# A change to a kernel

A Trainium2 kernel in raw Bass. Each change is traced through the code before it is run; then its result is given, and at the end why.

## The inputs

From the reference program:

~~~python
D_MODEL = 1024
BATCH = 1
SEQ = 256
DEPTH = 2
HEAD_DIM = 64
MIX_HALF = D_MODEL // 2
SGU_GROUPS = 4
SGU_WIDTH = MIX_HALF
SGU_GROUP_DIM = SGU_WIDTH // SGU_GROUPS
CHUNK = 128
DIFF_HEADS = MIX_HALF // (2 * HEAD_DIM)
DIFF_QK = DIFF_HEADS * 2 * HEAD_DIM
DIFF_V = DIFF_HEADS * 2 * HEAD_DIM
Q_BLOCK = 128
DIL_PAIRS = ((128, 1), (512, 4), (2048, 16))
DIL_GROUPS = len(DIL_PAIRS)
DIL_HEADS = MIX_HALF // HEAD_DIM
DIL_WIDTH = DIL_HEADS * HEAD_DIM
WIN_BLOCK = 128
CONV_WIDTH = MIX_HALF
CONV_K = 31
EVEN_IN = 2 * SGU_WIDTH + 2 * DIFF_QK + DIFF_V
ODD_IN = 2 * DIL_GROUPS * DIL_WIDTH + DIL_WIDTH + 2 * CONV_WIDTH
MIX_OUT = SGU_WIDTH + DIFF_V
N_EVEN = (DEPTH + 1) // 2
N_ODD = DEPTH // 2
N_EXPERTS = 16
N_EXPERT_GROUPS = 4
EXPERTS_PER_GROUP = N_EXPERTS // N_EXPERT_GROUPS
TOP_K = 2
EXPERT_FF = D_MODEL // 2
RMS_EPS = 1e-6
LN_EPS = 1e-5
kernel_name = 'hybrid_sgu_diffattn_dilated_conformer_moe'
~~~

The reference program's inputs, by name, type and shape:

~~~text
x: float32 [1, 256, 1024]
c: float32 [1, 1024]
norm1_g: float32 [2, 1024]
norm2_g: float32 [2, 1024]
ada_w: float32 [2, 1024, 6144]
ada_b: float32 [2, 6144]
ev_w_in: float32 [1, 1024, 2560]
ev_w_out: float32 [1, 1024, 1024]
sgu_ln_g: float32 [1, 512]
sgu_ln_b: float32 [1, 512]
sgu_w: float32 [1, 4, 128, 128]
sgu_b: float32 [1, 4, 128]
lam_q1: float32 [1, 64]
lam_k1: float32 [1, 64]
lam_q2: float32 [1, 64]
lam_k2: float32 [1, 64]
diff_subln_g: float32 [1, 128]
od_w_in: float32 [1, 1024, 4608]
od_w_out: float32 [1, 1024, 1024]
conv_w: float32 [1, 31, 512]
conv_b: float32 [1, 512]
conv_ln_g: float32 [1, 512]
conv_ln_b: float32 [1, 512]
router_w: float32 [1024, 16]
router_b: float32 [16]
moe_w_gu: float32 [2, 16, 1024, 1024]
moe_w_down: float32 [2, 16, 512, 1024]
final_g: float32 [1024]
~~~

## The kernel

This version passes the check below. Parts that the changes do not touch are left out, as marked.

~~~python
from contextlib import ExitStack
import concourse.bass as bass
from concourse import mybir
ALU = mybir.AluOpType
ACT = mybir.ActivationFunctionType
AX = mybir.AxisListType.X
F32 = mybir.dt.float32
F32R = mybir.dt.float32r
I32 = mybir.dt.int32
P = 128
D = 1024
KC = D // P
T = 2
CAP = 128
PANELS = 4
W = 512
# ... lines 17 to 20 left out
C_C, C_NG, C_ADAB, C_CONVB, C_CLG, C_CLB = 0, 8, 40, 136, 140, 144
# ... lines 22 to 24 left out
C_ALL = C_RW + KC * 16
# ... lines 26 to 43 left out
BODY = [body_items(True), body_items(False)]
PRE_AT = [0, len(PRE[0]) + 2 * len(BODY[0])]
BODY_AT = [PRE_AT[0] + len(PRE[0]), PRE_AT[1] + len(PRE[1])]
# ... lines 47 to 49 left out
        self.slot = at % PANELS
        rnd = at // PANELS
        self.landed = 16 * (rnd + 1) if i is None else i * (16 * per // PANELS) + 16 * (rnd + 1)
        self.done = rnd + 1 if i is None else i * (per // PANELS) + rnd + 1
        self.before = rnd if i is None else i * (per // PANELS) + rnd
def pre_place(l, item):
    return Place(PRE_AT[l] + PRE[l].index(item))
# ... lines 57 to 71 left out
QUARTER = 2 * W
PARTS = 4
TURN_PER = [10, 10]
MISC_PER = [14, 10]
# ... lines 76 to 87 left out
def trunk(nc, x, cols, rows, router_b, ada_w, ev_w_in, ev_w_out, sgu_w, od_w_in, od_w_out, w_gu, w_down,
          final_g, out):
    ctx = ExitStack()
    with ctx:
        def sb(name, shape, dt=F32):
            return ctx.enter_context(nc.sbuf_tensor(name, shape, dt))
        def sem(name):
            return ctx.enter_context(nc.semaphore(name))
# ... lines 96 to 98 left out
        hT = sb("hT", [P, KC, T * P])
        gb = sb("gb", [P, 2, D])
        col = sb("col", [P, C_ALL])
# ... lines 102 to 112 left out
        bank = [ctx.enter_context(nc.psum_tensor(f"bank{b}", [P, 512], F32)) for b in range(8)]
        mixT = xh[:, :, :].rearrange("p t (a n) -> p (t a) n", n=2 * P)
        def panel(s):
            return ring[:, s, :].rearrange("p (c n) -> p c n", c=KC)
# ... lines 117 to 131 left out
        scale = lambda l, s, c: mod[:, l, 24 * s + 8 + c:24 * s + 9 + c]
# ... lines 133 to 182 left out
        conv = view(6272, 4, 256)
# ... lines 184 to 192 left out
        ysb = view(6144, 1024)
        w_hi = sb("w_hi", [P, PARTS, QUARTER], F32R)
# ... lines 195 to 200 stand in the diff
        panel_done = [sem(f"panel_done{s}") for s in range(PANELS)]
        x_in, cols_in, rows_in, rb_in, fg_in, sguw_in = (sem(n) for n in (
            "x_in", "cols_in", "rows_in", "rb_in", "fg_in", "sguw_in"))
        out_sem = sem("out_stored")
        const_step, consts, dist_i, dist_done, sguw_masked = (sem(n) for n in (
            "const_step", "consts", "dist_i", "dist_done", "sguw_masked"))
        cact_ready = sem("cact_ready")
        ada_step = sem("ada_step")
        dve_step, act_step = sem("dve_step"), sem("act_step")
        x_ready, ssq_ready, pow_done, xh_ready, xT_ready = (sem(n) for n in (
            "x_ready", "ssq_ready", "pow_done", "xh_ready", "xT_ready"))
        hT_dve, hT_act = sem("hT_dve"), sem("hT_act")
        turn_full, turn_free = sem("turn_full"), sem("turn_free")
        misc_full, misc_free = sem("misc_full"), sem("misc_free")
        fill_done = [sem("fill_done0"), sem("fill_done1")]
        fill_act = [sem("fill_act0"), sem("fill_act1")]
        fill_dve = [sem("fill_dve0"), sem("fill_dve1")]
        score_done, score_out, p_ready, a_ready, lam_part = (sem(n) for n in (
            "score_done", "score_out", "p_ready", "a_ready", "lam_part"))
        lam_exp = sem("lam_exp")
        vn_ready, sgu_mixed, aout_ready, bout_ready = (sem(n) for n in (
            "vn_ready", "sgu_mixed", "aout_ready", "bout_ready"))
        sq_ready, conv_ready, xc_ready, xn_ready, dout_ready, ediff_ready, e_ready, cout_ready = (sem(n) for n in (
            "sq_ready", "conv_ready", "xc_ready", "xn_ready", "dout_ready", "ediff_ready", "e_ready", "cout_ready"))
        conv_step = sem("conv_step")
        lg_done, lgm_ready, pr_ready, oh_ready, rank_done, flag_ready = (sem(n) for n in (
            "lg_done", "lgm_ready", "pr_ready", "oh_ready", "rank_done", "flag_ready"))
        p_built, sil_ready, act_ready, y_out, tail_full, tail_free = (sem(n) for n in (
            "p_built", "sil_ready", "act_ready", "y_out", "tail_full", "tail_free"))
        ov_in = [sem(f"over_in{l}") for l in range(2)]
        ov_pe = [sem(f"over_pe{l}") for l in range(2)]
        ov_dve = [sem(f"over_dve{l}") for l in range(2)]
        ov_act = [sem(f"over_act{l}") for l in range(2)]
# ... lines 234 to 239 stand in the diff
        diag_ready = sem("diag_ready")
        ada_v = [ada_w[l].rearrange("(c p) (s j m) -> s j p c m", p=P, s=3, m=W) for l in range(2)]
# ... lines 242 to 245 left out
        dn_v = [w_down[l].rearrange("e (c p) m -> e p c m", p=P) for l in range(2)]
        def down_panel(s):
# ... lines 248 to 259 stand in the diff
                 [("in", n, h) for n, _ in OD_ORDER for h in range(2)] + [("out", j, t) for j in range(2) for t in range(2)]]
        DVE_EMPTIES = [{"k", "vd", 0, 1}, {"a", 0, 1}]
        def emptied(l, f):
            mine = FILLS[l][f][1] in DVE_EMPTIES[l]
# ... lines 264 to 275 stand in the diff
        @block.sync
        def _(sp):
            def load(pl, dst, src, wait):
                if wait:
                    sp.wait_ge(panel_done[pl.slot], pl.before)
                sp.dma_start(dst, src).then_inc(panel_in[pl.slot], 16)
            def load_pre(l):
                offs = dict(EV_ORDER if l == 0 else OD_ORDER)
                for k, (kind, n) in enumerate(PRE[l]):
                    pl = Place(PRE_AT[l] + k)
                    if kind == "ada":
                        src = ada_v[l][n // 4, n % 4]
                    elif kind == "in":
                        src = (ev_v if l == 0 else od_v)[:, :, offs[n]:offs[n] + W]
                    else:
                        src = out_v[l][:, :, n * W:(n + 1) * W]
# ... lines 292 to 295 left out
            def load_body(l):
                with sp.Fori(0, 2) as i:
                    for k, (kind, n) in enumerate(BODY[l]):
                        pl = Place(BODY_AT[l] + k, i, len(BODY[l]))
# ... lines 300 to 305 left out
            def overflow(l):
                sp.wait_ge(flag_ready, l + 1)
                over = sp.value_load(flag[0:1, l:l + 1])
                with sp.If(over > 0):
                    end = BODY_AT[l] + 2 * len(BODY[l])
                    for at in range(end - PANELS, end):
                        sp.wait_ge(panel_done[at % PANELS], at // PANELS + 1)
                    with sp.Fori(0, 4) as g:
                        for e in range(4):
                            sp.wait_ge(ov_pe[l], g * 15 + (1 if e == 0 else 2 + 3 * e))
                            sp.dma_start(panel(0), gu_v[l][0, g * 4 + e]).then_inc(ov_in[l], 16)
                            sp.dma_start(panel(1), gu_v[l][1, g * 4 + e]).then_inc(ov_in[l], 16)
                            sp.dma_start(down_panel(2), dn_v[l][g * 4 + e]).then_inc(ov_in[l], 16)
                    sp.wait_ge(ov_pe[l], 60)
            sp.dma_start(col[:, :], cols).then_inc(cols_in, 16)
# ... lines 321 to 325 left out
        def _(pool):
# ... lines 327 to 340 left out
            for v in range(8):
                ins = pool.memset(nslope[:, 0, v:v + 1], -(2.0 ** (-2 * (v // 2 + 1))))
                if v == 0:
                    ins.then_inc(part_used, PARTS)
                last = pool.memset(nslope[:, 1, v:v + 1], -(2.0 ** -(v + 1)))
            last.then_inc(half_step, 1)
# ... lines 347 to 367 left out
                     (mv[:, 2:4], mv[:, 0:2]), (rstd, rms_t), (rstd, rms_t)]
            def root(n):
# ... lines 370 to 377 stand in the diff
        @block.tensor
        def _(pe):
            turn, misc = Turn(TURN_PER), Turn(MISC_PER)
            def take(which):
                sems = turn_free if which is turn else misc_free
                if which.n or which.i is not None:
                    pe.wait_ge(sems, which.value())
            def give(which, ins):
                ins.then_inc(turn_full if which is turn else misc_full, 1)
                which.tick()
            def transposes(blocks, which=None, rows_=P):
                which = which or turn
                b = bank[6] if which is turn else bank[7]
                take(which)
                for k, src in enumerate(blocks):
                    ins = pe.transpose(b[:, k * P:(k + 1) * P], src, ident[:, :])
                give(which, ins)
            def norm_T(ph, meanwhile=lambda: None):
                pe.wait_ge(xh_ready, 2 * (ph + 1))
                for b in range(4):
                    for k in range(4):
                        c, t = 2 * b + k // 2, k % 2
                        ins = pe.transpose(bank[b][:, k * P:(k + 1) * P], xh[:, t, c * P:(c + 1) * P], ident[:, :])
# ... lines 401 to 407 stand in the diff
                for m in range(4):
                    ins = pe.matmul(bank[7][:, m:m + 1], acc[a][:, m * P:(m + 1) * P], ones[:, 0:1],
                                    start=True, stop=True)
                give(misc, ins)
            def gate_rows(l, s):
                for h in range(2):
                    take(misc)
                    for m in range(4):
                        c = 24 * s + 16 + 4 * h + m
                        ins = pe.matmul(bank[7][:, m * P:(m + 1) * P], mod[:, l, c:c + 1].to_broadcast([P, P]),
# ... lines 418 to 447 stand in the diff
                s_, p_ = (sc, pT) if l == 0 else (sc_o, pT_o)
                todo = list(between)
                for step in ATT_SEQ:
                    if step == "F":
                        if todo:
                            for f in todo.pop(0):
# ... lines 454 to 458 left out
                    if step[0] == "S":
# ... lines 460 to 477 left out
                    else:
                        if j in (0, 2):
                            take(misc)
                            if l == 0 and j == 0:
                                pe.wait_ge(*emptied(0, 7))
                        pe.wait_ge(turn_free, at_turn[n])
# ... lines 484 to 497 left out
            def even():
# ... lines 499 to 524 left out
                pe.wait_ge(turn_free, turn.n)
# ... lines 526 to 533 left out
            def odd():
                for f in range(10):
                    fill(1, f)
                pe.wait_ge(*emptied(1, 9))
                F = lambda f: (lambda: fill(1, f))
# ... lines 539 to 557 left out
                ada = lambda j: (lambda: ada_sum(acc_odd, j % 2, pre_place(1, ("ada", j))))
                attention(1, 0, [[F(10)], [F(11)], [F(12)], [F(13)]])
                conv_sums()
                ada(8)()
                pe.wait_ge(*emptied(1, 13))
                attention(1, 1, [[conv_squares, F(14)], [conv_rows, F(15), ada(9)], [F(16)],
                                 [F(17), ada(10), ada(11)]])
                pe.wait_ge(*emptied(1, 17))
                attention(1, 2, [])
                for t in range(T):
                    pe.wait_ge(cout_ready, 1)
                    transposes([qT[0].rearrange("p a b -> p (a b)")[:, t * 512 + c * P:t * 512 + (c + 1) * P]
# ... lines 570 to 576 stand in the diff
            def route(l):
                take(misc)
                for t in range(T):
                    for c in range(KC):
                        ins = pe.matmul(bank[7][:, t * 16:(t + 1) * 16], hT[:, c, t * P:(t + 1) * P],
                                        col[:, C_RW + c * 16:C_RW + (c + 1) * 16], start=(c == 0), stop=(c == KC - 1))
# ... lines 583 to 609 left out
            def experts(l):
                with pe.Fori(0, 2) as i:
# ... lines 612 to 619 left out
                    def up(n, kind):
                        b = bank[2 * (n % 2) + (kind == "U")]
                        pl = body_place(l, (kind, n), i)
                        if n >= 2:
                            pe.wait_ge(sil_ready if kind == "G" else act_ready, i * 8 + (n0 + n - 1))
                        for q in range(4):
                            k = quarter(n, kind, q)
                            hi, lo = (w[:, k % PARTS, :].rearrange("p (c n) -> p c n", c=2) for w in (w_hi, w_lo))
# ... lines 628 to 642 left out
                    def down(n):
                        pl = body_place(l, ("D", n), i)
# ... lines 645 to 649 left out
                        for c in range(4):
                            for h in range(2):
                                ins = pe.matmul(bank[4 + h][:, :], actT[n % 2][:, c, :], w[:, c, h * W:(h + 1) * W],
                                                start=(n % 4 == 0 and c == 0), stop=(n % 4 == 3 and c == 3),
                                                skip_group_check=True)
# ... lines 655 to 694 left out
            def overflow(l):
                pe.wait_ge(flag_ready, l + 1)
                over = pe.value_load(flag[0:1, l:l + 1])
                with pe.If(over > 0):
                    pe.wait_ge(tail_free, 8 * (l + 1))
                    with pe.Fori(0, 4) as g:
# ... lines 701 to 716 left out
                        for e in range(4):
# ... lines 718 to 728 left out
                            for c in range(4):
                                for h in range(2):
                                    ins = pe.matmul(bank[4 + h][:, :], actT[0][:, c, :],
                                                    down_panel(2)[:, c, h * W:(h + 1) * W],
                                                    start=(e == 0 and c == 0), stop=(e == 3 and c == 3),
                                                    skip_group_check=True)
# ... lines 735 to 757 left out
        def _(act):
            turn = Turn(TURN_PER)
            steps = [0]
            def turn_copy(dst, n):
                act.wait_ge(turn_full, turn.value(1))
                turn.tick()
                act.activation(dst, n, ACT.Copy).then_inc(turn_free, 1)
            def norm(ph):
                if ph == 0:
                    act.wait_ge(x_in, 16)
                else:
                    act.wait_ge(x_ready, ph + 1)
                for t in range(T):
                    act.activation(xh[:, t, :], xs[:, t, :], ACT.Square, accum_out=ssq[:, t:t + 1])\
                       .then_inc(ssq_ready, 1)
                if ph == 4:
                    return
                act.wait_ge(pow_done, NORM_ROOT[ph])
                for t in range(T):
                    act.activation(xh[:, t, :], xs[:, t, :], ACT.Copy, scale=rstd[:, t:t + 1]).then_inc(xh_ready, 1)
# ... lines 778 to 787 stand in the diff
                for v, h in enumerate(heads_of(hs)):
                    slope = 2.0 ** (-2 * (h // 2 + 1)) if l == 0 else 2.0 ** -(h + 1)
                    o = s_[n % 2][:, v * nk:(v + 1) * nk]
                    ins = act.activation(o, o, ACT.Exp, scale=slope, bias=nm[:, h:h + 1], accum_out=den[:, h:h + 1])
                ins.then_inc(p_ready, 1)
            def attention(l, g, between):
                base = 6 * (g if l == 0 else g + 1)
                s_, p_ = (sc, pT) if l == 0 else (sc_o, pT_o)
                todo = list(between)
# ... lines 797 to 805 stand in the diff
                        else:
                            exps(l, n, j, s_, nm_od[:, g, 8 * t:8 * t + 8], den_od[:, g, 8 * t:8 * t + 8])
                    elif step[0] == "T":
# ... lines 809 to 817 stand in the diff
                        c = 2 * h + m
                        for k in range(2):
                            r = slice(64 * k, 64 * k + 64)
                            ins = act.activation(qz[k][r, c, :], fill_bank(2 + h)[r, m * 256:(m + 1) * 256], ACT.Copy,
                                                 scale=0.125 * 4.0 ** (c + 1))
# ... lines 823 to 836 stand in the diff
                b = fill_bank(f)
                if name == "gate":
                    ins = act.activation(sg[:, 2 * h:2 * h + 2, :], b[:, :].rearrange("p (c n) -> p c n", c=2), ACT.Sigmoid)
                elif name == "v":
                    ins = act.activation(vv[:, h, :], b[:, :], ACT.Copy)
                elif name[0] == "q":
                    for m in range(2):
                        c = 2 * h + m
                        ins = act.activation(qT[int(name[1]) % 2][:, c, :], b[:, m * 256:(m + 1) * 256], ACT.Copy,
                                             scale=qscale[:, c:c + 1])
                else:
                    ins = act.activation(kT[int(name[1]) % 2][:, 2 * h:2 * h + 2, :],
# ... lines 849 to 869 stand in the diff
            def gather_cols(gg, l, half, b, src):
                for c in range(4):
                    cc = 4 * half + c
                    ins = act.activation(hg[gg][:, cc, :], src[:, c * P:(c + 1) * P], ACT.Identity,
                                         scale=scale(l, 1, cc), bias=shift(l, 1, cc))
                return ins
            def experts(l):
                with act.Fori(0, 2) as i:
                    turn.enter(l, i)
                    n0 = 16 * l
                    def gather(gg):
                        act.wait_ge(turn_full, turn.value(1))
                        turn.tick()
                        gather_cols(gg, l, 0, None, bank[6]).then_inc(turn_free, 1)
                        act.wait_ge(turn_free, turn.value())
                        act.activation(h_hi[:, gg, 0:4, :], hg[gg][:, 0:4, :], ACT.Copy).then_inc(h_hi_act, 1)
                    def act_T(n):
                        turn_copy(actT[n % 2], bank[6][:, :].rearrange("p (c n) -> p c n", c=4))
                    def split(n, kind):
                        pl = body_place(l, (kind, n), i)
                        act.wait_ge(panel_in[pl.slot], pl.landed)
                        for q in range(4):
                            k = quarter(n, kind, q)
                            act.wait_ge(part_used, used_at(l, i, k - PARTS))
                            act.activation(w_hi[:, k % PARTS, :], raw_quarter(pl, q), ACT.Copy).then_inc(hi_ready, 1)
                    split(0, "G")
                    gather(0)
                    for n in range(8):
# ... lines 898 to 900 left out
                        act.wait_ge(part_used, used_at(l, i, quarter(n, "G", 3)))
                        if n >= 2:
                            act.wait_ge(act_ready, i * 8 + (n0 + n - 1))
                        act.activation(sil[n % 2], bank[2 * (n % 2)][:, :], ACT.Silu).then_inc(sil_ready, 1)
# ... lines 905 to 910 left out
            def overflow(l):
                act.wait_ge(flag_ready, l + 1)
                over = act.value_load(flag[0:1, l:l + 1])
                with act.If(over > 0):
                    with act.Fori(0, 4) as g:
                        for e in range(4):
                            act.wait_ge(ov_pe[l], g * 15 + (3 + 3 * e))
                            act.activation(sil[0], bank[0][:, :], ACT.Silu).then_inc(ov_act[l], 1)
# ... lines 919 to 923 left out
            act.activation(cact, col[:, C_C:C_C + 8], ACT.Silu).then_inc(cact_ready, 1)
            for l in range(2):
# ... lines 926 to 931 stand in the diff
                experts(l)
                overflow(l)
            norm(4)
# ... lines 935 to 938 left out
        def _(dve):
# ... lines 940 to 949 left out
            def ada_acc(acc, j, pl, i=None):
                a = acc[j % 2]
                dve.wait_ge(panel_in[pl.slot], pl.landed)
# ... lines 953 to 956 left out
                for c in range(1, KC):
                    v = base + c
                    dve.wait_ge(ada_step, v if i is None else i * 28 + v)
                    ins = dve.scalar_tensor_tensor(out=a, in0=w[:, c, :], scalar=cact[:, c:c + 1], in1=a,
                                                   op0=ALU.mult, op1=ALU.add)
                    ins.then_inc(*((ada_step, 1) if c < KC - 1 else (panel_done[pl.slot], 1)))
            def ada_out(l, j):
                misc_in()
                o = bass.ds(j * 4, 4)
                bias = col[:, C_ADAB:C_ADAB + 96].rearrange("p (l k) -> p l k", l=2)
                dve.tensor_tensor(mod[:, l, o], bank[7][:, 0:4], bias[:, l, o], ALU.add).then_inc(misc_free, 1)
# ... lines 968 to 971 left out
            ada = lambda j: ada_acc(acc_even, j, pre_place(0, ("ada", j)))
            def open_phase(ph):
                l, s = ph // 2, ph % 2
# ... lines 975 to 977 left out
                dve.scalar_tensor_tensor(out=m, in0=m, scalar=1.0,
                                         in1=col[:, o:o + 8], op0=ALU.add, op1=ALU.mult).then_inc(x_ready, 1)
            def distances():
                rem, away = oo[:, 0:256].bitcast(I32), oo[:, 256:512]
                for k, d in ((2, 4), (3, 16)):
                    step(dve.tensor_single_scalar(rem, idx[:, :], d - 1, ALU.bitwise_and))
                    step(dve.tensor_copy(away, rem))
                    step(dve.tensor_scalar(away, away, 1.0, BIG, ALU.min, ALU.mult))
# ... lines 986 to 991 stand in the diff
            def norm(ph):
                l, s = ph // 2, ph % 2
                if ph:
                    rstd_of(ph)
                if s == 1:
                    gates_out(1)
                dve.wait_ge(x_ready, ph + 1)
                for c in range(4):
                    dve.wait_ge(xT_ready, 4 * ph + c // 2 + 1)
# ... lines 1001 to 1006 stand in the diff
                if n >= 2 and (l == 0 or n >= 8):
                    dve.wait_ge(turn_full, at_turn_of(l, n - 2))
                o = s_[n % 2].rearrange("p (h k) -> p h k", h=nh)
                step(dve.tensor_tensor(o, bank[4 + n % 2][:, :].rearrange("p (h k) -> p h k", h=nh),
                                       dist[:, d:d + 1, 2 * P - nk:2 * P].to_broadcast([P, nh, nk]), ALU.subtract))
# ... lines 1012 to 1045 left out
            def residual(l, f, k):
# ... lines 1047 to 1049 left out
                sem_, n = emptied(l, f + k)
                dve.tensor_tensor(tmp, fill_bank(f + k)[:, :], gb[:, 0, j * W:(j + 1) * W], ALU.mult).then_inc(sem_, 1)
# ... lines 1052 to 1054 left out
            def even():
# ... lines 1056 to 1088 left out
                for h in range(2):
                    wait_fill(dve, 0, 6 + h)
                    dve.tensor_copy(vv[:, h, :], fill_bank(6 + h)[:, :]).then_inc(fill_dve[0], 1)
# ... lines 1092 to 1103 left out
                for t in range(T):
                    dve.wait_ge(sgu_mixed, t + 1)
                    dve.wait_ge(fill_act[0], 5 + t)
                    for g in range(4):
                        o = uu[:, t, g * P:(g + 1) * P]
                        ins = dve.scalar_tensor_tensor(out=o, in0=bank[4 + t][:, g * P:(g + 1) * P],
                                                       scalar=col[:, C_SGUB + g:C_SGUB + g + 1], in1=o,
# ... lines 1111 to 1116 stand in the diff
                residual(0, 10, 1)
                ada_out(0, 9)
# ... lines 1119 to 1123 left out
            def odd():
                step(dve.memset(glu[:, :, 0:TAPS - 1], 0.0))
                for h in range(2):
                    wait_fill(dve, 1, 2 + h)
                    dve.wait_ge(fill_act[1], h + 1)
                    dve.tensor_tensor(glu[:, 2 * h:2 * h + 2, TAPS - 1:TAPS - 1 + 256],
                                      fill_bank(2 + h)[:, :].rearrange("p (c n) -> p c n", c=2),
# ... lines 1131 to 1133 left out
                def taps(js):
                    for j in js:
                        for c in range(4):
                            src = glu[:, c, j:j + 256]
# ... lines 1138 to 1150 left out
                def group(g, between):
                    for j in range(6):
                        t = att_fill(1, j)[0]
                        scores(1, 6 + 6 * g + j, j, sc_o, nm_od[:, g, 8 * t:8 * t + 8], 1 + g)
                        if j == 1:
                            between[0]()
                        if j == 5:
                            between[2]()
                        if j in (3, 5):
                            tt = 0 if j == 3 else 1
                            misc_in()
                            dve.tensor_copy(og[:, g, 8 * tt:8 * tt + 8, :],
                                            bank[7][:, :].rearrange("p (h n) -> p h n", h=8)).then_inc(misc_free, 1)
                        if j == 3:
                            between[1]()
                    between[3]()
# ... lines 1167 to 1169 left out
                nothing = lambda: None
# ... lines 1171 to 1174 left out
                dve.scalar_tensor_tensor(out=conv, in0=bank[7][:, 0:256].unsqueeze(1).to_broadcast([P, 4, 256]),
                                         scalar=-1.0 / 512, in1=conv, op0=ALU.mult, op1=ALU.add).then_inc(misc_free, 1)
                dve.wait_ge(misc_free, misc.n)
                dve.tensor_copy(stat[:, 0:1], conv[:, 0, 0:1]).then_inc(xc_ready, 1)
                ada_out(1, 8)
                def conv_rms():
# ... lines 1181 to 1186 left out
                    for t in range(T):
                        ins = dve.tensor_scalar(sg[:, 0, t * P:(t + 1) * P], ident[:, :], mv[:, 2 + t:3 + t], None, ALU.mult)
                    ins.then_inc(diag_ready, 1)
                def conv_norm():
                    misc_in()
                    dve.tensor_tensor(conv, bank[7][:, 0:256].unsqueeze(1).to_broadcast([P, 4, 256]), conv, ALU.mult)\
                       .then_inc(misc_free, 1)
                    dve.wait_ge(misc_free, misc.n)
                    dve.tensor_copy(stat[:, 2:3], conv[:, 0, 0:1]).then_inc(xn_ready, 1)
                    ada_odd(9)
                    ada_out(1, 9)
# ... lines 1198 to 1204 stand in the diff
                   .then_inc(ediff_ready, 1)
                dve.wait_ge(e_ready, 1)
# ... lines 1207 to 1213 left out
                    step(dve.tensor_tensor(og[:, g], og[:, g], w_od[:, g, :].unsqueeze(2).to_broadcast([P, 16, 64]), ALU.mult))
                cc = qT[0].rearrange("p a b -> p (a b)").rearrange("p (h n) -> p h n", h=16)
# ... lines 1216 to 1221 stand in the diff
                step(dve.tensor_reduce(one, vals, AX, ALU.max))
                bc = one.unsqueeze(2).to_broadcast([P, 2, width])
# ... lines 1224 to 1227 left out
                step(dve.tensor_tensor(dst, no, bc, ALU.is_equal))
            def route(l):
# ... lines 1230 to 1232 left out
                dve.tensor_tensor(lg, logits, one2[0].unsqueeze(2).to_broadcast([P, 2, 16]), ALU.subtract)\
# ... lines 1234 to 1295 left out
            def experts(l):
                with dve.Fori(0, 2) as i:
# ... lines 1298 to 1314 left out
                    def split(n, kind, quarters=range(4)):
                        pl = body_place(l, (kind, n), i)
# ... lines 1317 to 1328 left out
                    def y_group(gg):
                        pl = body_place(l, ("D", 4 * gg + 3), i)
# ... lines 1331 to 1473 left out
~~~

## The check

Each version is built for the chip and then run in the instruction-level simulator with its race detector on. The run must end, and the outputs must be finite and agree with the reference within bounds. A version can fail by a data race, a semaphore race, a deadlock, NaN or inf, wrong values, a read of memory that it has not written, or a refusal by the build. The simulator fills memory that was never written with NaN and refuses most reads of bytes that still belong to an earlier tile.

## Change 1, to the kernel above

~~~diff
--- before.py
+++ after.py
@@ -195,6 +195,8 @@
         w_lo = sb("w_lo", [P, PARTS, QUARTER], F32R)
         h_hi = sb("h_hi", [P, 2, KC, P], F32R)
         h_lo = sb("h_lo", [P, 2, KC, P], F32R)
+        xt_hi, xt_lo = (v[:, :, :, :].rearrange("p a b c -> p (a b c)").rearrange("p (c n) -> p c n", c=KC)
+                        for v in (h_hi, h_lo))
         rb_row = sb("rb_row", [P, 16])
         fgrow = hT[:, 0:4, :].rearrange("p c n -> p (c n)")
         panel_in = [sem(f"panel_in{s}") for s in range(PANELS)]
@@ -234,6 +236,7 @@
         final_ready = sem("final_ready")
         hi_ready, lo_ready, part_used = sem("hi_ready"), sem("lo_ready"), sem("part_used")
         h_hi_act, h_hi_dve, h_ready = sem("h_hi_act"), sem("h_hi_dve"), sem("h_ready")
+        xt_hi_act, xt_hi_dve, xt_ready = sem("xt_hi_act"), sem("xt_hi_dve"), sem("xt_ready")
         pow_asked = sem("pow_asked")
         half_step = sem("half_step")
         qz_zero = sem("qz_zero")
@@ -248,12 +251,19 @@
             return ring[:, s, :].rearrange("p (c m) -> p c m", c=4)
         def quarter(n, kind, q):
             return 4 * (2 * n + (kind == "U")) + q
+        MIXER_Q, BODY_Q = [0, 4 * 7 + 128], [4 * 7, 4 * 7 + 128 + 4 * 11]
         def hi_at(l, i, k):
-            return i * 64 + (128 * l + k + 1)
+            return BODY_Q[l] + k + 1 if i is None else i * 64 + (BODY_Q[l] + k + 1)
         def used_at(l, i, k):
-            return i * 64 + (128 * l + k + 1 + PARTS)
+            return hi_at(l, i, k + PARTS)
         def lo_at(l, i, k):
-            return i * 48 + (96 * l + 3 * (k // 4) + k % 4 + 1)
+            return i * 48 + (BODY_Q[l] // 4 * 3 + 3 * (k // 4) + k % 4 + 1)
+        def mixer_hi(l, p, q):
+            return MIXER_Q[l] + 4 * p + q + 1
+        def mixer_used(l, p, q):
+            return mixer_hi(l, p, q) + PARTS
+        def mixer_lo(l, p, q):
+            return MIXER_Q[l] // 4 * 3 + 3 * p + q + 1
         def raw_quarter(pl, q):
             return ring[:, pl.slot, q * QUARTER:(q + 1) * QUARTER]
         FILLS = [[("in", n, h) for n, _ in EV_ORDER for h in range(2)] + [("out", j, t) for j in range(2) for t in range(2)],
@@ -264,12 +274,7 @@
             n = sum((FILLS[l][g][1] in DVE_EMPTIES[l]) == mine for g in range(f + 1))
             return (fill_dve if mine else fill_act)[l], n
         def wait_fill(eng, l, f):
-            kind, name, h = FILLS[l][f]
-            if h == 1:
-                pl = pre_place(l, (kind, name))
-                eng.wait_ge(panel_done[pl.slot], pl.done)
-            else:
-                eng.wait_ge(fill_done[l], f // 2 + 1)
+            eng.wait_ge(part_used, mixer_used(l, f // 2, 3))
         def fill_bank(f):
             return bank[f % 4]
         block = ctx.enter_context(nc.Block())
@@ -370,8 +375,35 @@
                 to, of = roots[n]
                 pool.wait_ge(pow_asked, n + 1)
                 pool.tensor_tensor(to, of, minus_half.to_broadcast([P, of.shape[1]]), ALU.pow).then_inc(pow_done, 1)
-            for n in range(9):
-                root(n)
+            def split_panel(l, p, quarters=range(4)):
+                pl = pre_place(l, FILLS[l][2 * p][:2])
+                for q in quarters:
+                    k = 4 * p + q
+                    pool.wait_ge(hi_ready, mixer_hi(l, p, q))
+                    ins = pool.tensor_tensor(w_lo[:, k % PARTS, :], raw_quarter(pl, q),
+                                             w_hi[:, k % PARTS, :].bitcast(F32), ALU.subtract)
+                    ins.then_inc(*((lo_ready, 1) if q < 3 else (panel_done[pl.slot], 1)))
+            root(0)
+            split_panel(0, 0)
+            split_panel(0, 1)
+            root(1)
+            split_panel(0, 2, (0, 1))
+            root(2)
+            split_panel(0, 2, (2, 3))
+            split_panel(0, 3)
+            split_panel(0, 4)
+            root(3)
+            split_panel(0, 5)
+            root(4)
+            split_panel(0, 6)
+            root(5)
+            root(6)
+            for p in range(8):
+                split_panel(1, p)
+            root(7)
+            for p in range(8, 11):
+                split_panel(1, p)
+            root(8)
             pool.wait_ge(flag_ready, 2)
             pool.dma_start(fgrow, final_g.partition_broadcast(P)).then_inc(fg_in, 16)
             root(9)
@@ -401,7 +433,8 @@
                     ins.then_inc(xT_ready, 1)
                 meanwhile()
                 pe.wait_ge(hT_dve, 4 * (ph + 1))
-                pe.wait_ge(hT_act, 4 * (ph + 1))
+                if ph % 2 == 1:
+                    pe.wait_ge(hT_act, 4 * (ph + 1))
             def ada_sum(acc, a, pl):
                 take(misc)
                 pe.wait_ge(panel_done[pl.slot], pl.done)
@@ -418,30 +451,42 @@
                                         ident[:, :], start=True, stop=True)
                     give(misc, ins)
             def fill(l, f):
-                kind, name, h = FILLS[l][f]
+                p = f // 2
+                kind, name, _ = FILLS[l][f]
                 pl = pre_place(l, (kind, name))
-                if f >= 4:
+                banks = [fill_bank(2 * p), fill_bank(2 * p + 1)]
+                tokens = kind == "out" or name in ("v", "u", "vd")
+                if f % 2 == 0 and f >= 4:
                     pe.wait_ge(*emptied(l, f - 4))
-                if h == 0:
-                    pe.wait_ge(panel_in[pl.slot], pl.landed)
-                w, b = panel(pl.slot), fill_bank(f)
-                if kind == "out":
-                    for c in range(KC):
-                        ins = pe.matmul(b[:, :], mixT[:, c, h * P:(h + 1) * P], w[:, c, :],
-                                        start=(c == 0), stop=(c == KC - 1))
-                elif name in ("v", "u", "vd"):
-                    for c in range(KC):
-                        ins = pe.matmul(b[:, :], hT[:, c, h * P:(h + 1) * P], w[:, c, :],
-                                        start=(c == 0), stop=(c == KC - 1))
-                else:
-                    for m in range(2):
-                        for c in range(KC):
-                            ins = pe.matmul(b[:, m * 256:(m + 1) * 256], w[:, c, (2 * h + m) * P:(2 * h + m + 1) * P],
-                                            hT[:, c, :], start=(c == 0), stop=(c == KC - 1))
-                if h == 1:
-                    ins.then_inc(panel_done[pl.slot], 1)
-                else:
-                    ins.then_inc(fill_done[l], 1)
+                    pe.wait_ge(*emptied(l, f - 3))
+                if kind == "out" and name == 0 and f % 2 == 0:
+                    pe.wait_ge(xt_ready, 8 * l + 8)
+                for q in (2 * (f % 2), 2 * (f % 2) + 1):
+                    k = 4 * p + q
+                    hi, lo = (v[:, k % PARTS, :].rearrange("p (c n) -> p c n", c=2) for v in (w_hi, w_lo))
+                    if p == 0:
+                        pe.wait_ge(xt_ready, 8 * l + q + 1)
+                    def products(x_part, w_part, first, last):
+                        for c in range(2):
+                            for h in range(2):
+                                if tokens:
+                                    ins = pe.matmul(banks[h][:, :], x_part[:, 2 * q + c, h * P:(h + 1) * P], w_part[:, c, :],
+                                                    start=(first and c == 0), stop=(last and c == 1), skip_group_check=True)
+                                else:
+                                    for m in range(2):
+                                        ins = pe.matmul(banks[h][:, m * 256:(m + 1) * 256],
+                                                        w_part[:, c, (2 * h + m) * P:(2 * h + m + 1) * P],
+                                                        x_part[:, 2 * q + c, :], start=(first and c == 0 and m == 0),
+                                                        stop=(last and c == 1), skip_group_check=True)
+                        return ins
+                    pe.wait_ge(hi_ready, mixer_hi(l, p, q))
+                    products(xt_hi, hi, q == 0, False)
+                    products(xt_lo, hi, False, False)
+                    if q < 3:
+                        pe.wait_ge(lo_ready, mixer_lo(l, p, q))
+                    else:
+                        pe.wait_ge(panel_done[pl.slot], pl.done)
+                    products(xt_hi, lo, False, q == 3).then_inc(part_used, 1)
             def attention(l, g, between):
                 base = 6 * (g if l == 0 else g + 1)
                 q, k = qT[g % 2], kT[g % 2]
@@ -570,7 +615,6 @@
                                 for c in range(4)])
                 gate_rows(1, 0)
                 pe.wait_ge(turn_free, turn.n)
-                pe.wait_ge(dout_ready, 4)
                 for f in range(18, 22):
                     fill(1, f)
                 gate_rows(1, 1)
@@ -778,10 +822,28 @@
                 l, s = ph // 2, ph % 2
                 if ph == 0:
                     act.wait_ge(x_ready, 1)
+                if ph == 2:
+                    split_panel(1, 0)
                 for c in range(4, 8):
                     act.wait_ge(xT_ready, 4 * ph + c // 2 + 1)
                     act.activation(hT[:, c, :], bank[c // 2][:, 256 * (c % 2):256 * (c % 2) + 256], ACT.Identity,
                                    scale=scale(l, s, c), bias=shift(l, s, c)).then_inc(hT_act, 1)
+                    if s == 0 and c % 2 == 1:
+                        act.wait_ge(hT_act, 4 * ph + c - 3)
+                        act.activation(xt_hi[:, c - 1:c + 1, :], hT[:, c - 1:c + 1, :], ACT.Copy).then_inc(xt_hi_act, 1)
+            def split_panel(l, p, quarters=range(4)):
+                pl = pre_place(l, FILLS[l][2 * p][:2])
+                for q in quarters:
+                    k = 4 * p + q
+                    act.wait_ge(panel_in[pl.slot], pl.landed)
+                    act.wait_ge(part_used, mixer_used(l, p, q - PARTS))
+                    act.activation(w_hi[:, k % PARTS, :], raw_quarter(pl, q), ACT.Copy).then_inc(hi_ready, 1)
+            def mixed_hi(dst, src, sem_, n):
+                act.wait_ge(sem_, n)
+                act.activation(dst, src, ACT.Copy).then_inc(xt_hi_act, 1)
+            def mixed_T(k, c0, t):
+                turn_copy(mixT[:, c0:c0 + 4, t * P:(t + 1) * P], bank[6][:, :].rearrange("p (c n) -> p c n", c=4))
+                mixed_hi(xt_hi[:, c0:c0 + 4, t * P:(t + 1) * P], mixT[:, c0:c0 + 4, t * P:(t + 1) * P], turn_free, turn.n)
             def exps(l, n, j, s_, nm, den):
                 t, hs, nh, nk = att_fill(l, j)
                 act.wait_ge(score_out, n + 1)
@@ -797,9 +859,10 @@
                 for step in ATT_SEQ:
                     j = int(step[1]) if len(step) > 1 else 0
                     n, t = base + j, att_fill(l, j)[0]
-                    if step == "F" and todo:
-                        f = todo.pop(0)
-                        empty_odd(f)
+                    if step == "F":
+                        if todo:
+                            for f in todo.pop(0):
+                                f()
                     elif step[0] == "S":
                         if l == 0:
                             exps(l, n, j, s_, nm_ev[:, t, :], den_ev[:, t, :])
@@ -809,9 +872,11 @@
                         w = 2 * P if l == 0 else 4 * P
                         turn_copy(p_[n % 2][:, 0:w], bank[6][:, 0:w])
             def even():
+                split_panel(0, 1)
                 for h in range(2):
                     wait_fill(act, 0, h)
                     act.activation(vg[:, h, :], fill_bank(h)[:, :], ACT.Gelu_apprx_tanh).then_inc(fill_act[0], 1)
+                split_panel(0, 2)
                 for h in range(2):
                     wait_fill(act, 0, 2 + h)
                     for m in range(2):
@@ -823,14 +888,16 @@
                     ins.then_inc(fill_act[0], 1)
                 act.wait_ge(lam_part, 1)
                 act.activation(lam_t[:, 2:4], lam_t[:, 0:2], ACT.Exp).then_inc(lam_exp, 1)
-                attention(0, 0, [])
+                split_panel(0, 3)
+                S = lambda p, *q: (lambda: split_panel(0, p, q))
+                attention(0, 0, [[S(4, 0, 1)], [S(4, 2, 3)], [S(5, 0, 1)]])
                 for h in range(2):
                     wait_fill(act, 0, 8 + h)
                     act.activation(uu[:, h, :], fill_bank(8 + h)[:, :], ACT.Gelu_apprx_tanh).then_inc(fill_act[0], 1)
+                split_panel(0, 5, (2, 3))
                 for k in range(4):
-                    t = k % 2
-                    turn_copy(mixT[:, 4 * (k // 2):4 * (k // 2) + 4, t * P:(t + 1) * P],
-                              bank[6][:, :].rearrange("p (c n) -> p c n", c=4))
+                    mixed_T(k, 4 * (k // 2), k % 2)
+                split_panel(0, 6)
             def empty_odd(f):
                 _, name, h = FILLS[1][f]
                 wait_fill(act, 1, f)
@@ -849,21 +916,32 @@
                                          b[:, :].rearrange("p (c n) -> p c n", c=2), ACT.Copy)
                 ins.then_inc(fill_act[1], 1)
             def odd():
-                for f in (0, 1, 4, 5, 6, 7, 8, 9):
-                    empty_odd(f)
-                attention(1, 0, [10, 11, 12, 13])
+                S = lambda p, *q: (lambda: split_panel(1, p, q))
+                E = lambda f: (lambda: empty_odd(f))
+                for p in range(5):
+                    split_panel(1, p + 1)
+                    if p != 1:
+                        empty_odd(2 * p)
+                        empty_odd(2 * p + 1)
+                attention(1, 0, [[S(6, 0, 1)], [S(6, 2, 3), E(10), E(11)], [S(7, 0, 1)], [S(7, 2, 3), E(12), E(13)]])
                 act.wait_ge(xc_ready, 1)
                 act.activation(sg, conv, ACT.Square).then_inc(sq_ready, 1)
-                attention(1, 1, [14, 15, 16, 17])
-                attention(1, 2, [])
+                def conv_out():
+                    act.wait_ge(xn_ready, 1)
+                    for c in range(4):
+                        act.activation(mixT[:, 4 + c, :], conv[:, c, :], ACT.Silu, scale=col[:, C_CLG + c:C_CLG + c + 1],
+                                       bias=col[:, C_CLB + c:C_CLB + c + 1]).then_inc(dout_ready, 1)
+                def conv_hi():
+                    for c in (4, 6):
+                        mixed_hi(xt_hi[:, c:c + 2, :], mixT[:, c:c + 2, :], dout_ready, c - 2)
+                attention(1, 1, [[S(8, 0, 1)], [S(8, 2, 3), E(14), E(15)], [S(9, 0, 1), conv_out],
+                                 [S(9, 2, 3), E(16), E(17)]])
+                attention(1, 2, [[conv_hi]])
                 act.wait_ge(ediff_ready, 1)
                 act.activation(e_od, e_od, ACT.Exp).then_inc(e_ready, 1)
-                act.wait_ge(xn_ready, 1)
-                for c in range(4):
-                    act.activation(mixT[:, 4 + c, :], conv[:, c, :], ACT.Silu, scale=col[:, C_CLG + c:C_CLG + c + 1],
-                                   bias=col[:, C_CLB + c:C_CLB + c + 1]).then_inc(dout_ready, 1)
                 for t in range(T):
-                    turn_copy(mixT[:, 0:4, t * P:(t + 1) * P], bank[6][:, :].rearrange("p (c n) -> p c n", c=4))
+                    mixed_T(t, 0, t)
+                split_panel(1, 10)
             def route(l):
                 act.wait_ge(lgm_ready, l + 1)
                 act.activation(pr, lg, ACT.Exp).then_inc(pr_ready, 1)
@@ -926,6 +1004,7 @@
                 norm(2 * l)
                 if l == 0:
                     turn_copy(wT, bank[6][:, :].rearrange("p (c n) -> p c n", c=4))
+                    split_panel(0, 0)
                 even() if l == 0 else odd()
                 norm(2 * l + 1)
                 route(l)
@@ -986,6 +1065,9 @@
                     dve.scalar_tensor_tensor(out=dist[:, k, :], in0=dist[:, 0, :], scalar=1.0 / d, in1=away,
                                              op0=ALU.mult, op1=ALU.add).then_inc(dist_done, 1)
                     dve.wait_ge(dist_done, k - 1)
+            def low_part(cs, ts, src):
+                dve.tensor_tensor(xt_lo[:, cs, ts], src[:, cs, ts], xt_hi[:, cs, ts].bitcast(F32), ALU.subtract)\
+                   .then_inc(xt_ready, 1)
             def rstd_of(ph):
                 dve.wait_ge(ssq_ready, 2 * (ph + 1))
                 dve.tensor_scalar(rms_t, ssq, 1.0 / D, RMS_EPS, ALU.mult, ALU.add).then_inc(pow_asked, 1)
@@ -1001,6 +1083,15 @@
                     dve.tensor_scalar(hT[:, c, :], bank[c // 2][:, 256 * (c % 2):256 * (c % 2) + 256],
                                       scale(l, s, c), shift(l, s, c),
                                       ALU.mult, ALU.add).then_inc(hT_dve, 1)
+                    if s == 0 and c % 2 == 1:
+                        dve.wait_ge(hT_dve, 4 * ph + c + 1)
+                        dve.tensor_copy(xt_hi[:, c - 1:c + 1, :], hT[:, c - 1:c + 1, :]).then_inc(xt_hi_dve, 1)
+                        dve.wait_ge(xt_hi_dve, ph + c // 2 + 1)
+                        low_part(slice(c - 1, c + 1), slice(0, 2 * P), hT)
+                if s == 0:
+                    for k in range(2):
+                        dve.wait_ge(xt_hi_act, 6 * l + k + 1)
+                        low_part(slice(4 + 2 * k, 6 + 2 * k), slice(0, 2 * P), hT)
             def scores(l, n, j, s_, nm, d):
                 t, hs, nh, nk = att_fill(l, j)
                 dve.wait_ge(score_done, n + 1)
@@ -1111,6 +1202,9 @@
                                                        op0=ALU.add, op1=ALU.mult)
                     ins.then_inc(aout_ready, 1)
                 gates_out(0)
+                for k in range(4):
+                    dve.wait_ge(xt_hi_act, 2 + k + 1)
+                    low_part(slice(4 * (k // 2), 4 * (k // 2) + 4), slice((k % 2) * P, (k % 2 + 1) * P), mixT)
                 ada(9)
                 residual(0, 10, 0)
                 ada(10)
@@ -1198,7 +1292,11 @@
                 group(1, [conv_rms, conv_norm, lambda: ada_odd(10), lambda: ada_odd(11)])
                 ada_out(1, 10)
                 ada_out(1, 11)
-                group(2, [nothing] * 4)
+                def conv_lo():
+                    for k in range(2):
+                        dve.wait_ge(xt_hi_act, 8 + k + 1)
+                        low_part(slice(4 + 2 * k, 6 + 2 * k), slice(0, 2 * P), mixT)
+                group(2, [nothing, conv_lo, nothing, nothing])
                 step(dve.tensor_tensor(nmin, nm_od[:, 0, :], nm_od[:, 1, :], ALU.min))
                 step(dve.tensor_tensor(nmin, nmin, nm_od[:, 2, :], ALU.min))
                 dve.tensor_tensor(e_od, nmin.unsqueeze(1).to_broadcast([P, 3, 16]), nm_od, ALU.subtract)\
@@ -1216,6 +1314,9 @@
                 step(dve.tensor_tensor(cc, og[:, 0], og[:, 1], ALU.add))
                 dve.tensor_tensor(cc, cc, og[:, 2], ALU.add).then_inc(cout_ready, 1)
                 gates_out(0)
+                for t in range(T):
+                    dve.wait_ge(xt_hi_act, 10 + t + 1)
+                    low_part(slice(0, 4), slice(t * P, (t + 1) * P), mixT)
                 for k in range(4):
                     residual(1, 18, k)
             def first_of(dst, vals, width, one, tmp):
~~~

### Trace

1. The hunks in order.
 - Views `xt_hi`, `xt_lo` over `h_hi`, `h_lo` ([P,2,8,128] as [P,8,256]); three semaphores `xt_hi_act`, `xt_hi_dve`, `xt_ready`.
 - Offsets `MIXER_Q`, `BODY_Q`; `hi_at`, `used_at`, `lo_at`; new `mixer_*`; `wait_fill` now waits on `part_used`.
 - Pool gains `split_panel` between its roots, writing `w_lo` and raising `lo_ready` or `panel_done`.
 - PE: `norm_T` drops the `hT_act` wait in even phases; `fill` becomes three products per quarter; the `dout_ready` wait goes.
 - ACT: `w_hi` splits, `xt_hi` copies, `conv_out` moved earlier.
 - DVE: `low_part` into `xt_lo`, called in norm, even and odd.

2. Part counts. Does the body still start at the right number? Layer 0 has 5 input names and 2 outputs: 7 panels, 28 quarters. Layer 1 has 22 fills (`range(18, 22)` is last), hence 11 panels, 44 quarters. A body loop has two trips of 64. So the starts are 0, 28, 156, 200, equal to `MIXER_Q` and `BODY_Q`. The low counts are three quarters of these: 0, 21, 117, 150, matching `// 4 * 3`.

3. Reuse of a part. Pool seeds `part_used` with 4. ACT writes part k after `mixer_used(l, p, q - PARTS)` = base + 4p + q + 1. For k=0 that is 1, met by the seed; for k=4 it is 5, seed plus one PE increment; for layer 1, p=0, q=3 it is 160 = 4 + 156, all of layer 0. The increment sits on the last product using `lo`. Does `w_lo` have its own guard? Pool waits `hi_ready` for the same k, which ACT raises only after that use, so it is covered.

4. Raw panel release. Pool's q=3 raises `panel_done`; it waited for ACT's copy of q=3, and ACT copied q=0..2 earlier. Can Pool's q=0..2 reads still run? Each Q7 core takes its partitions of instructions one after another, as the Trainium skill's GPSIMD page states, so the fourth completing on all cores covers them. SP's `wait_ge(panel_done, pl.before)` therefore guards the DMA.

5. Two raisers of `lo_ready`. Pool raises it in mixers, DVE in bodies. Could a layer 1 Pool increment overtake a DVE one? ACT's `split_panel(1, 0)` in `norm(2)` follows `wait_ge(x_ready, 3)`, raised by DVE after its body work, so no. `panel_done` has DVE, Pool and PE raisers, but rounds of one slot are chained through SP's load.

6. `xt` counts. `xt_hi_act`: norm 2, even 4, norm 2, `conv_hi` 2, `mixed_T` 2, total 12. DVE waits 1,2; 3..6; 7,8 (6*1+k+1); 9,10; 11,12. `xt_hi_dve`: `ph + c // 2 + 1` gives 1,2 and at ph=2 gives 3,4. `xt_ready`: 4 + 4 per layer; PE waits `8 * l + q + 1` and `8 * l + 8`. ACT's self wait `4 * ph + c - 3` is 2 then 4, and 10 then 12. All agree.

7. Overwriting `xt` while input products read it. In even, ACT passes `wait_fill(act, 0, 8 + h)`, part_used 4*4+8 = 24, so all five input panels are consumed before `mixed_T`. In odd, `conv_hi` runs in `attention(1, 2)`, after `E(16), E(17)` waited for p=8, the last input panel. `low_part` waits for those copies. Covered; later `gather_cols` lies behind the residuals.

8. The dropped `hT_act` wait. Norm leaves banks 0,1 to DVE and 2,3 to ACT. Fill p=0 writes banks 0,1 behind `hT_dve`. Fill p=1 writes 2,3: by then PE has waited `xt_ready` 8l+4, which needs `xt_hi_act` from ACT's c=7 copy, itself behind `hT_act`. Banks 2,3 are empty by then.

9. Accumulation flags. Token fills: start at q=0, c=0 once per bank. Others: start only at m=0; m=1 goes into columns 256..511 without start. The PSUM page of the Trainium skill says the first start clears the whole bank's bits, so m=1 overwrites, then adds. Both banks of a pair are open across two `fill` calls; fills 10 and 11 are split around attention, which the printed lines place in banks 4 to 7. The waits on `f - 4` and `f - 3` cover both banks.

10. Products against data. Quarter q is 1024 columns = chunks 2q and 2q+1 of 512, matched by `x_part[:, 2 * q + c]`. Output [128,512] or [128,256] fits a bank. `low_part` and Pool read F32 bitcasts and write F32R in SBUF; Pool touches no PSUM. hi·hi, lo·hi and hi·lo are all present.

11. Moved `conv_out`. It writes `mixT[:, 4:8]` after `xn_ready`, raised after `conv` is normalised; `conv_hi` waits `dout_ready` 2 then 4. The removed PE wait is replaced by `xt_ready` 16, whose producers waited on `dout_ready`.

12. Could the new order stall? Odd: PE `F(14)`, `F(15)` use p7, split by Pool before `root(7)`. `S(8,0,1)` needs `F(14)`, `S(8,2,3)` needs `F(15)`. `root(7)` is asked in `conv_rms`, after `conv_squares`, none needing p8. `F(16)` is third, after Pool resumes. `S(6,0,1)` needs `F(10)`, whose p5 split ACT issued before attention. Then `split_panel(1, 10)` follows `mixed_T`, and p9 uses `xt_ready` 16 from DVE, so no cycle. Even: `split_panel(0, 6)` needs p5 used, which needs the four `low_part` calls after `mixed_T`; these precede it on ACT.

13. Roots 1 to 4 within even, `ATT_SEQ`, `PRE`, and the place of PE's `wT` transposes are left out. The Pool sequence asks p0, p1 before `root(1)`, consistent with `vg` coming from p0; no cycle follows from printed lines.

14. Weighing. No race or miscount was found. The riskiest new access is PE's fill p=1 writing banks 2 and 3 without the `hT_act` wait, closed by `pe.wait_ge(xt_ready, 8 * l + q + 1)`. The residual doubt is a stall through the unprinted order of the roots. The forecast is a pass.

Verdict before the run: it passes the check (chance of passing: 71 in 100).

### Result

The version passed the check.

## Why change 1 passed

A near version failed with a data race:

~~~text
PsumBankConflict: PSUM bank conflict (core 0): PE WRITE(bank1) and the earlier DVE READ(bank1) both use PSUM bank 1, partitions 0-31, and nothing orders them: the earlier instruction is DVE instruction #44 and engine PE is only synchronized with DVE instructions through #42.
[cut]
~~~

From that version to this one:

~~~diff
--- before.py
+++ after.py
@@ -433,6 +433,6 @@
                     ins.then_inc(xT_ready, 1)
                 meanwhile()
+                pe.wait_ge(hT_dve, 4 * (ph + 1))
                 if ph % 2 == 1:
-                    pe.wait_ge(hT_dve, 4 * (ph + 1))
                     pe.wait_ge(hT_act, 4 * (ph + 1))
             def ada_sum(acc, a, pl):
~~~

The change gates the first panel quarter by quarter. `fill` waits `pe.wait_ge(xt_ready, 8 * l + q + 1)`, and for q=0 it then writes both `fill_bank(0)` and `fill_bank(1)`.

In norm, DVE reads bank 0 at c=0,1 and bank 1 at c=2,3. The first `xt_ready` increment comes from `low_part` right after c=1, so it orders nothing about bank 1. What does is the wait left unconditional in `norm_T`, `pe.wait_ge(hT_dve, 4 * (ph + 1))`. It asks for 4 in phase 0 and 12 in phase 2, that is, all four DVE reads.

The near version kept that wait only for odd phases. Its message names PE writing bank1 against DVE instruction #44 reading bank1, with PE synchronized only through #42. Likely #42 is that first `low_part` and #44 a bank 1 read at c=2 or c=3; the message gives no source lines.

The rule comes from the message and the code, and the PSUM page agrees: two engines on one bank and quadrant at once collide. Banks 2 and 3 need no `hT_act` wait, because `xt_ready` 8l+4 follows ACT's last copy, and fill p=1 comes after it.

On a chip. No chip run of this version is shown, and a pass in the simulator leaves that open.

The trace in hindsight. Step 8 decided it: "Fill p=0 writes banks 0,1 behind `hT_dve`". That is the line the near version lost. It does not spell out why `xt_ready` alone would fall short, namely that count 8l+1 precedes the c=2,3 reads, and step 14 named banks 2 and 3 as the riskiest access instead.

The counts recompute: starts 0, 28, 156, 200; low counts 0, 21, 117, 150; 12 `xt_hi_act` increments; 24 for the last even input panel.

Step 13 rested on left-out lines for the roots and `ATT_SEQ`; the pass settles for the simulator that the printed order does not stall.

To carry over. When a whole-phase wait is replaced by finer per-quarter waits, check that each count covers the previous reads of every PSUM bank the first quarter writes, not only the operand bytes it reads.
